# Start-up of the first dense product: input load split into column halves on two queues, first weight tile loaded and cut in four blocks, TensorE order rearranged to match

A Trainium2 kernel in raw Bass, reviewed for correctness before it was run.

## The reference

~~~python
import math
import jax, jax.numpy as jnp
from jax import lax
import numpy as np
D_MODEL = 1024
BATCH = 1
SEQ = 256
DEPTH = 2
N_MIXERS = 4
RMS_EPS = 1e-6
HEAD_DIM = 64
N_BUCKETS = 32
MAX_DISTANCE = 1024
N_BIAS_HEADS = D_MODEL // HEAD_DIM
POOL_WINDOWS = (2, 4, 8, 16)
N_POOL_GROUPS = len(POOL_WINDOWS)
POOL_GROUP = D_MODEL // N_POOL_GROUPS
DIL_PAIRS = ((128, 1), (512, 4), (2048, 16))
DIL_HEADS = D_MODEL // HEAD_DIM
DIFF_HEADS = D_MODEL // (2 * HEAD_DIM)
Q_BLOCK = 128
GQA_Q_HEADS = D_MODEL // HEAD_DIM
GQA_KV_HEADS = 4
GQA_WINDOW = 128
D_FF = 7 * D_MODEL // 2
N_EXPERTS = 8
TOP_K = 2
kernel_name = "hybrid_interleaved_encoder"
def _rmsnorm(x, g):
    xf = x.astype(jnp.float32)
    y = xf * lax.rsqrt(jnp.mean(xf * xf, axis=-1, keepdims=True) + RMS_EPS)
    return (y * g.astype(jnp.float32)).astype(x.dtype)
def _rel_bucket(rel):
    half = N_BUCKETS // 2
    max_exact = half // 2
    n = jnp.abs(rel)
    big = max_exact + (jnp.log(jnp.maximum(n, 1).astype(jnp.float32) / max_exact)
                       / math.log(MAX_DISTANCE / max_exact) * (half - max_exact)).astype(jnp.int32)
    big = jnp.minimum(big, half - 1)
    return jnp.where(rel > 0, half, 0) + jnp.where(n < max_exact, n, big)
def _block_len(length):
    for c in (64, 32, 16, 8):
        if length % c == 0:
            return c
    return length
def _pool_mixer(h, w_in, w_group, scale, w_out):
    b, s, _ = h.shape
    u = (h @ w_in).reshape(b, s, N_POOL_GROUPS, POOL_GROUP)
    cs = jnp.cumsum(u.astype(jnp.float32), axis=1)
    cs = jnp.concatenate([jnp.zeros_like(cs[:, :1]), cs], axis=1)
    pos = jnp.arange(s)
    pooled = []
    for g, w in enumerate(POOL_WINDOWS):
        lo = jnp.clip(pos - w // 2, 0, s)
        hi = jnp.clip(pos + (w - w // 2), 0, s)
        cnt = (hi - lo).astype(jnp.float32)
        pooled.append((cs[:, hi, g] - cs[:, lo, g]) / cnt[None, :, None])
    pooled = jnp.stack(pooled, axis=2).astype(u.dtype)
    mixed = pooled - u
    y = jnp.einsum('bsgc,gcd->bsgd', mixed, w_group).reshape(b, s, -1) * scale
    return y @ w_out
def _strided_band_attention(q, k, v, dil, half, rel_bias):
    b, s, h, c = q.shape
    L = s // dil
    qb = _block_len(L)
    nb = L // qb
    kb = qb + 2 * half
    def split(t):
        return t.reshape(b, L, dil, h, c).transpose(0, 2, 3, 1, 4)
    qs, ks, vs = split(q), split(k), split(v)
    pad = ((0, 0), (0, 0), (0, 0), (half, half), (0, 0))
    idx = jnp.arange(nb)[:, None] * qb + jnp.arange(kb)[None, :]
    kw = jnp.pad(ks, pad)[:, :, :, idx]
    vw = jnp.pad(vs, pad)[:, :, :, idx]
    qr = qs.reshape(b, dil, h, nb, qb, c)
    logits = jnp.einsum('brhnqc,brhnkc->brhnqk', qr, kw).astype(jnp.float32) * (c ** -0.5)
    rel = jnp.arange(kb)[None, :] - half - jnp.arange(qb)[:, None]
    kpos = idx - half
    valid = (jnp.abs(rel) <= half)[None] & ((kpos >= 0) & (kpos < L))[:, None, :]
    bias = rel_bias[_rel_bucket(rel * dil)].astype(jnp.float32).transpose(2, 0, 1)
    logits = jnp.where(valid, logits + bias[:, None], -jnp.inf)
    lse = jax.nn.logsumexp(logits, axis=-1)
    p = jnp.exp(logits - lse[..., None]).astype(v.dtype)
    o = jnp.einsum('brhnqk,brhnkc->brhnqc', p, vw)
    o = o.reshape(b, dil, h, L, c).transpose(0, 3, 1, 2, 4).reshape(b, s, h, c)
    lse = lse.reshape(b, dil, h, L).transpose(0, 3, 1, 2).reshape(b, s, h)
    return o, lse
def _dilated_mixer(hn, w_in, w_out, rel_bias):
    b, s, _ = hn.shape
    n_groups = len(DIL_PAIRS)
    qkv = (hn @ w_in).reshape(b, s, n_groups, 3, DIL_HEADS, HEAD_DIM)
    outs, lses = [], []
    for g, (win, dil) in enumerate(DIL_PAIRS):
        o, lse = _strided_band_attention(qkv[:, :, g, 0], qkv[:, :, g, 1], qkv[:, :, g, 2],
                                         dil, win // (2 * dil), rel_bias)
        outs.append(o)
        lses.append(lse)
    wts = jax.nn.softmax(jnp.stack(lses, axis=0), axis=0)
    o = jnp.sum(jnp.stack(outs, axis=0) * wts[..., None].astype(hn.dtype), axis=0)
    return o.reshape(b, s, -1) @ w_out
def _diff_mixer(hn, w_in, lam_vecs, subln, w_out, rel_bias, layer):
    b, s, d = hn.shape
    qkv = hn @ w_in
    q = qkv[..., :d].reshape(b, s, DIFF_HEADS, 2, HEAD_DIM)
    k = qkv[..., d:2 * d].reshape(b, s, DIFF_HEADS, 2, HEAD_DIM)
    v = qkv[..., 2 * d:].reshape(b, s, DIFF_HEADS, 2 * HEAD_DIM)
    lam_init = 0.8 - 0.6 * math.exp(-0.3 * layer)
    lv = lam_vecs.astype(jnp.float32)
    lam = jnp.exp(jnp.sum(lv[0] * lv[1])) - jnp.exp(jnp.sum(lv[2] * lv[3])) + lam_init
    scale = HEAD_DIM ** -0.5
    nq = s // Q_BLOCK
    qblocks = jnp.moveaxis(q.reshape(b, nq, Q_BLOCK, DIFF_HEADS, 2, HEAD_DIM), 1, 0)
    kpos = jnp.arange(s)
    def one_block(args):
        qblk, n = args
        rel = kpos[None, :] - (n * Q_BLOCK + jnp.arange(Q_BLOCK))[:, None]
        bias = rel_bias[_rel_bucket(rel)].astype(jnp.float32)
        bias = bias.reshape(Q_BLOCK, s, DIFF_HEADS, 2).transpose(2, 3, 0, 1)
        logits = jnp.einsum('bqhjc,bkhjc->bhjqk', qblk, k).astype(jnp.float32) * scale + bias
        p = jax.nn.softmax(logits, axis=-1)
        a = (p[:, :, 0] - lam * p[:, :, 1]).astype(v.dtype)
        return jnp.einsum('bhqk,bkhc->bqhc', a, v)
    o = lax.map(one_block, (qblocks, jnp.arange(nq)))
    o = jnp.moveaxis(o, 0, 1).reshape(b, s, DIFF_HEADS, 2 * HEAD_DIM)
    o = _rmsnorm(o, subln) * (1.0 - lam_init)
    return o.reshape(b, s, d) @ w_out
def _window_mixer(hn, w_in, sink, w_out, rel_bias):
    b, s, _ = hn.shape
    grp = GQA_Q_HEADS // GQA_KV_HEADS
    W = GQA_WINDOW
    nqc = GQA_Q_HEADS * HEAD_DIM
    nkc = GQA_KV_HEADS * HEAD_DIM
    qkv = hn @ w_in
    q = qkv[..., :nqc].reshape(b, s, GQA_KV_HEADS, grp, HEAD_DIM)
    k = qkv[..., nqc:nqc + nkc].reshape(b, s, GQA_KV_HEADS, HEAD_DIM)
    v = qkv[..., nqc + nkc:].reshape(b, s, GQA_KV_HEADS, HEAD_DIM)
    nb = s // W
    kb = 3 * W
    idx = jnp.arange(nb)[:, None] * W + jnp.arange(kb)[None, :]
    pad = ((0, 0), (W, W), (0, 0), (0, 0))
    kw = jnp.pad(k, pad)[:, idx]
    vw = jnp.pad(v, pad)[:, idx]
    qr = q.reshape(b, nb, W, GQA_KV_HEADS, grp, HEAD_DIM)
    logits = jnp.einsum('bnqhgc,bnjhc->bnhgqj', qr, kw).astype(jnp.float32) * (HEAD_DIM ** -0.5)
    rel = jnp.arange(kb)[None, :] - W - jnp.arange(W)[:, None]
    kpos = idx - W
    valid = (jnp.abs(rel) <= W)[None] & ((kpos >= 0) & (kpos < s))[:, None, :]
    bias = rel_bias[_rel_bucket(rel)].astype(jnp.float32).transpose(2, 0, 1)
    bias = bias.reshape(GQA_KV_HEADS, grp, W, kb)
    logits = jnp.where(valid[:, None, None], logits + bias, -jnp.inf)
    sk = sink.astype(jnp.float32).reshape(GQA_KV_HEADS, grp)[:, :, None, None]
    m = jnp.maximum(jnp.max(logits, axis=-1, keepdims=True), sk)
    e = jnp.exp(logits - m)
    p = e / (jnp.sum(e, axis=-1, keepdims=True) + jnp.exp(sk - m))
    o = jnp.einsum('bnhgqj,bnjhc->bnqhgc', p.astype(v.dtype), vw)
    return o.reshape(b, s, -1) @ w_out
def _swiglu(h, w_gate_up, w_down):
    gu = h @ w_gate_up
    g, u = gu[..., :D_FF], gu[..., D_FF:]
    return (jax.nn.silu(g) * u) @ w_down
def _moe(h, router, w_gate_up, w_down):
    logits = (h @ router).astype(jnp.float32)
    top_v, top_i = lax.top_k(logits, TOP_K)
    gates = jax.nn.softmax(top_v, axis=-1)
    gate_full = jnp.sum(jax.nn.one_hot(top_i, N_EXPERTS, dtype=jnp.float32) * gates[..., None], axis=-2)
    gate_full = gate_full.astype(h.dtype)
    y = jnp.zeros_like(h)
    for e in range(N_EXPERTS):
        y = y + gate_full[..., e:e + 1] * _swiglu(h, w_gate_up[e], w_down[e])
    return y
def setup_inputs(seed: int = 0) -> dict:
    key = jax.random.key(seed)
    ks = jax.random.split(key, 24)
    f32 = jnp.float32
    def nrm(k, shape, scale):
        return jax.random.normal(k, shape, f32) * scale
    n_a = len(range(0, DEPTH, N_MIXERS))
    n_b = len(range(1, DEPTH, N_MIXERS))
    n_c = len(range(2, DEPTH, N_MIXERS))
    n_d = len(range(3, DEPTH, N_MIXERS))
    n_f = len(range(0, DEPTH, 2))
    n_m = len(range(1, DEPTH, 2))
    D = D_MODEL
    n_dil = len(DIL_PAIRS)
    gqa_cols = (GQA_Q_HEADS + 2 * GQA_KV_HEADS) * HEAD_DIM
    return {
        "x": nrm(ks[0], (BATCH, SEQ, D), 1.0),
        "rel_bias": nrm(ks[1], (N_BUCKETS, N_BIAS_HEADS), 0.5),
        "norm_mix": 1.0 + nrm(ks[2], (DEPTH, D), 0.1),
        "norm_ffn": 1.0 + nrm(ks[3], (DEPTH, D), 0.1),
        "norm_final": 1.0 + nrm(ks[4], (D,), 0.1),
        "a_w_in": nrm(ks[5], (n_a, D, D), D ** -0.5),
        "a_w_group": nrm(ks[6], (n_a, N_POOL_GROUPS, POOL_GROUP, POOL_GROUP), POOL_GROUP ** -0.5),
        "a_scale": 1.0 + nrm(ks[7], (n_a, D), 0.1),
        "a_w_out": nrm(ks[8], (n_a, D, D), D ** -0.5),
        "b_w_in": nrm(ks[9], (n_b, D, n_dil * 3 * DIL_HEADS * HEAD_DIM), D ** -0.5),
        "b_w_out": nrm(ks[10], (n_b, DIL_HEADS * HEAD_DIM, D), (DIL_HEADS * HEAD_DIM) ** -0.5),
        "c_w_in": nrm(ks[11], (n_c, D, 3 * D), D ** -0.5),
        "c_lambda": nrm(ks[12], (n_c, 4, HEAD_DIM), 0.1),
        "c_subln": 1.0 + nrm(ks[13], (n_c, 2 * HEAD_DIM), 0.1),
        "c_w_out": nrm(ks[14], (n_c, D, D), D ** -0.5),
        "d_w_in": nrm(ks[15], (n_d, D, gqa_cols), D ** -0.5),
        "d_sink": nrm(ks[16], (n_d, GQA_Q_HEADS), 1.0),
        "d_w_out": nrm(ks[17], (n_d, GQA_Q_HEADS * HEAD_DIM, D), (GQA_Q_HEADS * HEAD_DIM) ** -0.5),
        "f_w_gate_up": nrm(ks[18], (n_f, D, 2 * D_FF), D ** -0.5),
        "f_w_down": nrm(ks[19], (n_f, D_FF, D), D_FF ** -0.5),
        "m_router": nrm(ks[20], (n_m, D, N_EXPERTS), D ** -0.5),
        "m_w_gate_up": nrm(ks[21], (n_m, N_EXPERTS, D, 2 * D_FF), D ** -0.5),
        "m_w_down": nrm(ks[22], (n_m, N_EXPERTS, D_FF, D), D_FF ** -0.5),
    }
def reference(x, rel_bias, norm_mix, norm_ffn, norm_final,
              a_w_in, a_w_group, a_scale, a_w_out,
              b_w_in, b_w_out,
              c_w_in, c_lambda, c_subln, c_w_out,
              d_w_in, d_sink, d_w_out,
              f_w_gate_up, f_w_down,
              m_router, m_w_gate_up, m_w_down):
    for i in range(DEPTH):
        mixer = i % N_MIXERS
        slot = i // N_MIXERS
        hn = _rmsnorm(x, norm_mix[i])
        if mixer == 0:
            y = _pool_mixer(hn, a_w_in[slot], a_w_group[slot], a_scale[slot], a_w_out[slot])
        elif mixer == 1:
            y = _dilated_mixer(hn, b_w_in[slot], b_w_out[slot], rel_bias)
        elif mixer == 2:
            y = _diff_mixer(hn, c_w_in[slot], c_lambda[slot], c_subln[slot], c_w_out[slot], rel_bias, i)
        else:
            y = _window_mixer(hn, d_w_in[slot], d_sink[slot], d_w_out[slot], rel_bias)
        x = x + y
        hn = _rmsnorm(x, norm_ffn[i])
        if i % 2 == 0:
            y = _swiglu(hn, f_w_gate_up[i // 2], f_w_down[i // 2])
        else:
            y = _moe(hn, m_router[i // 2], m_w_gate_up[i // 2], m_w_down[i // 2])
        x = x + y
    return _rmsnorm(x, norm_final)
_drawn_inputs = setup_inputs
def setup_inputs(seed=0):
    import zlib
    import numpy as np
    out = dict(_drawn_inputs(seed))
    spreads = {}
    factors = {}
    for name, (base, spread) in spreads.items():
        noise = np.random.default_rng([zlib.crc32(name.encode()), seed]).standard_normal(out[name].shape)
        drawn = base * np.exp(spread * noise) if base else spread * noise
        out[name] = __import__('jax').numpy.asarray(drawn.astype(out[name].dtype))
    for name, factor in factors.items():
        out[name] = (out[name] * factor).astype(out[name].dtype)
    return out
~~~

## The kernel before

This version passed the check below.

Parts that the change does not touch are left out, as marked.

~~~python
from contextlib import ExitStack
import concourse.bass as bass
from concourse import mybir
P = 128
RAW = 7
CUT = 3
D = 1024
S = 256
NT = S // P
KD = D // P
FF = 3584
KF = FF // P
SLABS = FF // 512
HD = 64
HEADS = 16
HH = HEADS // 2
E = 8
CAP = 128
OVER = (2 * S) // (CAP + 1)
ITEMS = E + OVER
EPS = 1e-6
SHIFT = 1000.0
BIG = 1.0e30
ALU = mybir.AluOpType
ACT = mybir.ActivationFunctionType
# ... lines 26 to 29 left out
T_IN = 0
T_GROUP = 4
T_OUT = 5
T_FFN = 9
DOWN = 4 * SLABS
DT = KF // 4
FFN_TILES = DOWN + 2 * DT
T_ATT = T_FFN + FFN_TILES
HALF_TILES = 20
T_MOE = T_ATT + 2 * HALF_TILES
PAIRS0 = SLABS * NT
def encoder(nc, x_in, rel_bias, gains_t, norm_ffn, norm_final, a_w_in, a_w_group, a_scale, a_w_out,
            b_w_in, b_w_out, f_w_gate_up, f_w_down, m_router, m_w_gate_up, m_w_down,
            c_ident, c_pool, c_bucket, c_band, c_class, c_tri, c_iota, out):
    with ExitStack() as ctx:
        sem = lambda name: ctx.enter_context(nc.semaphore(name))
        psum = lambda name: ctx.enter_context(nc.psum_tensor(name, [P, 512], F32))
        arena_bytes = (nc.sbuf_usable_end - nc.sbuf_base - 64) // 64 * 64
        arena = ctx.enter_context(nc.sbuf_tensor("arena", [P, arena_bytes // 4], F32))
# ... lines 49 to 100 left out
        mixTl = place("mixTl", [KD, S], F32R)
        yTh = place("yTh", [KD, S], F32R)
        yTl = place("yTl", [KD, S], F32R)
        bucket = place("bucket", [512], F32, parts=32)
# ... lines 105 to 122 left out
        eTh = place("eTh", [KD, P], F32R)
        eTl = place("eTl", [KD, P], F32R)
        at_h = top[0]
        squares = place("squares", [NT, D], F32)
        top[0] = at_h
        hTh = place("hTh", [KF, P], F32R)
        hTl = place("hTl", [KF, P], F32R)
        mbuf = place("mbuf", [2, 512], F32)
        msilu, mh = mbuf[:, 0], mbuf[:, 1]
        yh = place("yh", [D], F32R)
        yl = place("yl", [D], F32R)
        sel = place("sel", [NT, P], F32R)
        selT = place("selT", [NT, P], F32R)
        tiny = place("tiny", [16, 16], F32)
        scrap = place("scrap", [2 + 5 * OVER, E], F32)
        idx = place("idx", [NT, 8], U32)
        G, U, T, X, Y0, Y1, S0, S1 = (psum(n) for n in ("bG", "bU", "bT", "bX", "bY0", "bY1", "bS0", "bS1"))
        toep_dram = nc.dram_tensor("toeplitz", (HEADS, 512), F32, kind="Internal").ap()
        x_in_done = sem("x_in_done")
        spare_zero = sem("spare_zero")
        c_in = [sem(f"const{i}") for i in range(13)]
        raw_full = [sem(f"raw_full{i}") for i in range(RAW)]
        hi_done, lo_done, tile_used = sem("hi_done"), sem("lo_done"), sem("tile_used")
        chain = sem("chain")
        ms_done, std_done, hn_done = sem("ms_done"), sem("std_done"), sem("hn_done")
        rstd_done, x_sum, sq_done = sem("rstd_done"), sem("x_sum"), sem("sq_done")
        rdiag_done, rcols_psum, rcols_done = sem("rdiag_done"), sem("rcols_psum"), sem("rcols_done")
        tx_psum, tx_hi, tx_lo = sem("tx_psum"), sem("tx_hi"), sem("tx_lo")
        u_act, u_dve = sem("u_act"), sem("u_dve")
        mix_psum, mix_hi, mix_lo = sem("mix_psum"), sem("mix_hi"), sem("mix_lo")
        grp_psum, grp_hi, grp_lo = sem("grp_psum"), sem("grp_hi"), sem("grp_lo")
        toep_psum, toep_sb, toep_out = sem("toep_psum"), sem("toep_sb"), sem("toep_out")
        silu_done, h_ready = sem("silu_done"), sem("h_ready")
        ht_psum, ht_hi, ht_lo = sem("ht_psum"), sem("ht_hi"), sem("ht_lo")
        pj_act, pj_dve = sem("pj_act"), sem("pj_dve")
        rev_full = [sem("rev_full0"), sem("rev_full1")]
        bias_ready = sem("bias_ready")
# ... lines 160 to 170 left out
        y_hi, y_lo, sc_psum, x_added = sem("y_hi"), sem("y_lo"), sem("sc_psum"), sem("x_added")
        x_final, out_ready, stored = sem("x_final"), [sem("out_ready0"), sem("out_ready1")], sem("stored")
        C_IDENT, C_GAINT, C_BUCKET, C_RELB, C_POOL, C_SCALE, C_BAND, C_CLASS, C_TRI, C_IOTA, C_ROUTER, C_GAIN3, C_GAIN4 = range(13)
        CONST = [
            (ident[:], c_ident), (gainT[:], gains_t), (bucket[:], c_bucket), (relb[:], rel_bias),
# ... lines 176 to 181 left out
        def ffn_tile(gate_up, down, t):
            if t < DOWN:
                j, part, kh = t // 4, t % 4 // 2, t % 2
                c = part * FF + j * 512
                return gate_up[kh * 512:kh * 512 + 512, c:c + 512]
            n, kh = divmod(t - DOWN, DT)
            return down[kh * 512:kh * 512 + 512, n * 512:n * 512 + 512]
        def tile_source(t):
            if t < T_GROUP:
                return a_w_in[0][t % 2 * 512:t % 2 * 512 + 512, t // 2 * 512:t // 2 * 512 + 512]
            if t < T_FFN:
                t -= T_OUT
                return a_w_out[0][t % 2 * 512:t % 2 * 512 + 512, t // 2 * 512:t // 2 * 512 + 512]
            if t < T_ATT:
                return ffn_tile(f_w_gate_up[0], f_w_down[0], t - T_FFN)
            if t < T_MOE:
                half, s = divmod(t - T_ATT, HALF_TILES)
                if s < 18:
                    c = s // 2 * 1024 + half * 512
                    return b_w_in[0][s % 2 * 512:s % 2 * 512 + 512, c:c + 512]
                return b_w_out[0][half * 512:half * 512 + 512, (s - 18) * 512:(s - 17) * 512]
            return ffn_tile(m_w_gate_up[0, 0], m_w_down[0, 0], t - T_MOE)
        def make_hi(act, t, item=0):
            act.wait_ge(raw_full[t % RAW], item * (16 * (FFN_TILES // RAW)) + 16 * (t // RAW + 1))
            if t >= CUT:
                act.wait_ge(tile_used, item * FFN_TILES + t - CUT + 1)
            nc.scalar.activation(whi[:, t % CUT], raw[:, t % RAW], ACT.Copy).then_inc(hi_done, 1)
        def make_lo(dve, t, item=0):
            dve.wait_ge(hi_done, item * FFN_TILES + t + 1)
            if t >= CUT:
                dve.wait_ge(tile_used, item * FFN_TILES + t - CUT + 1)
            nc.vector.tensor_tensor(wlo[:, t % CUT], raw[:, t % RAW], whi[:, t % CUT].bitcast(F32),
                                    ALU.subtract).then_inc(lo_done, 1)
        def wblk(t, b):
            s = t % CUT
            return whi[:, s, b * 512:b * 512 + 512], wlo[:, s, b * 512:b * 512 + 512]
        def mm3(pe, dst, a, b, start, stop):
            pe.matmul(dst, a[0], b[0], start=start, stop=False)
            pe.matmul(dst, a[1], b[0], start=False, stop=False)
            return pe.matmul(dst, a[0], b[1], start=False, stop=stop)
        def tok(h, l, kb, tb):
            return h[:, kb, tb * P:tb * P + P], l[:, kb, tb * P:tb * P + P]
        sets = (G, U, Y0, Y1), (T, X, S0, S1)
        tbanks = T, X, S1
        def score_banks(p, odd):
            return ((Y0, Y1), (T, X))[odd] if p == 0 else ((G, U), (Y0, Y1))[odd]
        block = ctx.enter_context(nc.Block())
        @block.sync
        def _(sp):
            for a in range(4):
                sp.dma_start(x[a % 2 * 64:a % 2 * 64 + 64, a // 2, :],
                             x_in[0].rearrange("(m a) d -> a m d", a=4)[a]).then_inc(x_in_done, 16)
            def load(t, item=0, src=None):
                if t >= RAW:
                    sp.wait_ge(lo_done, item * FFN_TILES + t - RAW + 1)
                if t == T_GROUP:
                    dst = raw[:, t % RAW].rearrange("p (b n) -> p b n", n=256)
                    src = a_w_group[0].rearrange("g (c p) n -> p (g c) n", p=P)
                else:
                    dst = raw[:, t % RAW].rearrange("p (k n) -> p k n", n=512)
                    src = (tile_source(t) if src is None else src).rearrange("(k p) n -> p k n", p=P)
                sp.dma_start(dst, src).then_inc(raw_full[t % RAW], 16)
            def load_rev(c):
                if c == 0:
                    sp.wait_ge(toep_out, 16)
                    sp.wait_ge(x_sum, 4)
                if c >= 2:
                    sp.wait_ge(bias_ready, 2 * (c - 1))
                for a in range(4):
                    src = bass.AP(toep_dram.tensor, 2 * c * 512 + a, [[4, 64], [512, 2], [1, S]])
                    sp.dma_start(biasrev[a % 2 * 64:a % 2 * 64 + 64, c % 2, a // 2], src).then_inc(rev_full[c % 2], 16)
            for t in range(T_MOE + CUT):
                load(t)
                for half in range(2):
                    t0 = T_ATT + half * HALF_TILES
                    for late in range(2):
                        if t == t0 + RAW + CUT + 6 * late:
                            load_rev(4 * half + 2 * late)
                            load_rev(4 * half + 2 * late + 1)
            def item_tiles(i, e, e_next=None):
                gu, dn = m_w_gate_up[0, bass.ds(e, 1)], m_w_down[0, bass.ds(e, 1)]
                gu, dn = gu.rearrange("o k n -> (o k) n"), dn.rearrange("o k n -> (o k) n")
                for t in range(CUT, FFN_TILES):
                    load(T_MOE + t, i, ffn_tile(gu, dn, t))
                if e_next is None:
                    return
                gu = m_w_gate_up[0, bass.ds(e_next, 1)].rearrange("o k n -> (o k) n")
                for t in range(CUT):
                    load(T_MOE + FFN_TILES + t, i, ffn_tile(gu, dn, t))
            with sp.Fori(0, E - 1) as i:
                item_tiles(i, i, i + 1)
            sp.wait_ge(ids_ready, 2)
            n_last = sp.value_load(ids[0:1, 0:1], min_val=E - 1, max_val=ITEMS - 1)
            with sp.Fori(E - 1, ITEMS - 1) as i:
                with sp.If(i < n_last):
                    e = sp.value_load(ids[0:1, bass.ds(i - (E - 2), 1)], min_val=0, max_val=E - 1)
                    e_next = sp.value_load(ids[0:1, bass.ds(i - (E - 3), 1)], min_val=0, max_val=E - 1)
                    item_tiles(i, e, e_next)
                with sp.Else():
                    sp.nop()
            item_tiles(n_last, sp.value_load(ids[0:1, bass.ds(n_last - (E - 2), 1)], min_val=0, max_val=E - 1))
            for a in range(4):
                if a % 2 == 0:
                    sp.wait_ge(out_ready[a // 2], 1)
                sp.dma_start(out[0].rearrange("(m a) d -> a m d", a=4)[a],
                             hn[a % 2 * 64:a % 2 * 64 + 64, a // 2, :]).then_inc(stored, 16)
            sp.wait_ge(stored, 64)
        @block.gpsimd
        def _(pool):
            nc.gpsimd.memset(mixTh[:, 0:4].bitcast(F32), 0.0).then_inc(spare_zero, 1)
            pool.wait_ge(c_in[C_BAND], 16)
            pool.wait_ge(c_in[C_CLASS], 16)
            per_part = 2 * 2 * 2 * S
            for h in range(HEADS):
# ... lines 296 to 300 left out
                for qt in range(2):
                    base = ((c % 2 * 2 + qt) * 2 + h % 2) * S + S - 1
                    rev = lambda a0, na: bass.AP(biasrev[:].tensor, base - a0, [[per_part, P], [-1, na], [-4, 64]])
                    to = bias[:, h % 4, qt]
                    nc.gpsimd.tensor_tensor(to[:, 0:S].rearrange("p (a m) -> p a m", a=4), rev(0, 4),
# ... lines 306 to 309 left out
                            classes[:, g].rearrange("p (a m) -> p a m", a=2), ALU.add)
                last.then_inc(bias_ready, 1)
            pool.wait_ge(x_sum, 8)
            pool.wait_ge(c_in[C_GAIN3], 16)
            for tb in range(NT):
                nc.gpsimd.tensor_tensor(hn[:, tb], x[:, tb], gain[:, 0], ALU.mult).then_inc(hn_done, 1)
            for t in (selT, yh, yl):
                last = nc.gpsimd.memset(t[:].bitcast(F32), 0.0)
            last.then_inc(y_lo, 1)
            pool.wait_ge(x_final, 1)
            pool.wait_ge(c_in[C_GAIN4], 16)
            nc.gpsimd.tensor_tensor(hn[:, 1], x[:, 1], gain[:, 1], ALU.mult).then_inc(hn_done, 1)
        @block.tensor
        def _(pe):
            def tile_ready(t, item=0):
                pe.wait_ge(lo_done, item * FFN_TILES + t + 1)
            def turn_x(n, kh):
                if n == 0:
                    pe.wait_ge(x_in_done, 64)
                else:
                    pe.wait_ge(x_sum, (2, 4, 8)[n - 1] - 1 + kh)
                for b, bank in ((0, G), (1, U)) if kh == 0 else ((2, T), (3, X)):
                    for kk in range(2):
                        for tb in range(NT):
                            mm = pe.transpose(bank[:, kk * S + tb * P:kk * S + tb * P + P],
                                              x[:, tb, (2 * b + kk) * P:(2 * b + kk + 1) * P], ident[:])
                    mm.then_inc(tx_psum, 1)
            def dense(t0, xh, xl, kbs, banks, after=(), amid=None):
                done = 0
                for n, ks in enumerate(kbs):
                    tile_ready(t0 + n)
                    for tb in range(NT):
                        if amid is not None and n == 0 and tb == 1:
                            amid()
                        for b, kb in enumerate(ks):
                            mm = mm3(pe, banks[tb][:], tok(xh, xl, kb, tb), wblk(t0 + n, b),
                                     start=done + b == 0, stop=n == len(kbs) - 1 and b == len(ks) - 1)
                    done += len(ks)
                    mm.then_inc(tile_used, 1)
                    if n < len(after):
                        after[n]()
            KH = [range(0, 4), range(4, 8)]
            def spare(count, rows, cols):
                for _ in range(count):
                    pe.matmul(S1[:], rows, cols.rearrange("p k s -> p (k s)"), start=True, stop=True)
            pe.wait_ge(spare_zero, 2)
            spare(14, yTh[:, 0, 0:P], mixTh[:, 0:2])
            pe.wait_ge(c_in[C_IDENT], 16)
            turn_x(0, 0)
            turn_x(0, 1)
            spare(5, yTh[:, 0, 0:P], mixTh[:, 0:2])
            spare(5, yTh[:, 1, P:2 * P], mixTh[:, 2:4])
            spare(5, mixTh[:, 0, 0:P], mixTh[:, 2:4])
            pe.wait_ge(tx_lo, 2)
            dense(T_IN, xTh, xTl, KH, (G, U), [lambda: pe.wait_ge(tx_lo, 4)])
            pe.wait_ge(c_in[C_BUCKET], 16)
            pe.wait_ge(c_in[C_RELB], 16)
            pe.matmul(S0[0:HEADS, :], relb[:], bucket[:], start=True, stop=True).then_inc(toep_psum, 1)
            dense(T_IN + 2, xTh, xTl, KH, (Y0, Y1))
            pe.wait_ge(u_act, 2)
            pe.wait_ge(u_dve, 2)
            pe.wait_ge(c_in[C_POOL], 16)
            pe.wait_ge(toep_sb, 1)
            for b, bank in enumerate((T, X, S0, S1)):
                for kk in range(2):
                    cb = 2 * b + kk
                    for tb in range(NT):
                        mm = pe.matmul(bank[:, kk * S:kk * S + S], u[:, tb, cb * P:cb * P + P],
                                       poolM[:, tb, cb // 2, :], start=tb == 0, stop=tb == NT - 1)
                mm.then_inc(mix_psum, 1)
            tile_ready(T_GROUP)
            for g, bank in enumerate((G, U, Y0, Y1)):
                pe.wait_ge(mix_lo, g + 1)
                for db in range(2):
                    for cb in range(2):
                        c = g * 512 + cb * S + db * P
                        w = whi[:, T_GROUP % CUT, c:c + P], wlo[:, T_GROUP % CUT, c:c + P]
                        r = mixTh[:, 2 * g + cb, :], mixTl[:, 2 * g + cb, :]
                        mm = mm3(pe, bank[:, db * S:db * S + S], w, r, start=cb == 0, stop=cb == 1)
                mm.then_inc(*((tile_used, 1) if g == 3 else (grp_psum, 1)))
            pe.wait_ge(grp_lo, 2)
            dense(T_OUT, yTh, yTl, KH, (T, X), [lambda: pe.wait_ge(grp_lo, 4)])
            dense(T_OUT + 2, yTh, yTl, KH, (Y0, Y1), [lambda: turn_x(1, 0)])
            pe.wait_ge(tx_lo, 6)
            def turn_hidden(j, width, src, ready):
                pe.wait_ge(h_ready, ready)
# ... lines 396 to 399 left out
            for j in range(SLABS):
# ... lines 401 to 403 left out
                if j == 0:
                    dense(t, xTh, xTl, KH, (G, S0), [lambda: pe.wait_ge(tx_lo, 8)], amid=lambda: turn_x(1, 1))
                else:
                    dense(t, xTh, xTl, KH, (G, S0))
# ... lines 408 to 414 left out
            for n in range(2):
                for qn, ks in enumerate(down):
# ... lines 417 to 422 left out
                    for tb in range(NT):
                        for b, kb in enumerate(ks):
                            mm = mm3(pe, acc[n][tb][:], (dTh[:, kb, tb], dTl[:, kb, tb]), wblk(t, b),
                                     start=kb == 0, stop=kb == KF - 1)
                    mm.then_inc(tile_used, 1)
                    if n == 0 and qn == 0:
                        turn_hidden(SLABS - 1, NT, lambda tb: dh[:, tb], NT * SLABS)
                    if n == 1 and qn == DT - 2:
                        turn_x(2, 0)
            pe.wait_ge(tx_lo, 10)
            def slab_read(n):
                if n % 3 == 2:
# ... lines 435 to 437 left out
            for half in range(2):
# ... lines 439 to 462 left out
                for s in range(9):
# ... lines 464 to 469 left out
                    if half == 1 and s == 0:
                        pe.wait_ge(x_sum, 5)
                    if s % 3 == 2:
                        dense(t0 + 2 * s, xTh, xTl, KH, banks, [lambda: scores(0)] if s == 8 else ())
                        continue
                    for kh in range(2):
                        tile_ready(t0 + 2 * s + kh)
                        for cb in range(4):
                            if n == 0 and kh == 0 and cb == 2:
                                turn_x(2, 1)
                            if half == 1 and s == 0 and kh == 0 and cb == 2:
                                pe.wait_ge(x_sum, 6)
                            if n == 0 and kh == 1 and cb == 2:
                                pe.wait_ge(rdiag_done, 1)
# ... lines 484 to 486 left out
                            for b in range(4):
                                kb = 4 * kh + b
                                h_, l_ = wblk(t0 + 2 * s + kh, b)
                                mm = mm3(pe, banks[cb][:, 0:S], (h_[:, cb * P:cb * P + P], l_[:, cb * P:cb * P + P]),
                                         (xTh[:, kb], xTl[:, kb]), start=kb == 0, stop=kb == KD - 1)
                        mm.then_inc(tile_used, 1)
                        if n == 0 and kh == 0:
                            pe.wait_ge(tx_lo, 12)
                for p in range(HH // 2):
                    pair = half * 4 + p
# ... lines 497 to 532 left out
                project(0, 0, [3])
                project(0, 1, [3]).then_inc(tile_used, 1)
                project(1, 1, range(4))
                if half == 1:
                    turn_x(3, 0)
                project(1, 0, [3]).then_inc(tile_used, 1)
            spare(6, oTh[:, 0, 0:P], oTh[:, 2:4])
            turn_x(3, 1)
            spare(2, oTh[:, 0, 0:P], oTh[:, 2:4])
            pe.wait_ge(rt_lo, 1)
            pe.wait_ge(tx_lo, 14)
            for kb in range(KD):
                if kb == KD // 2:
                    pe.wait_ge(tx_lo, 16)
                mm = mm3(pe, Y0[0:E, 0:S], (routh[:, kb], routl[:, kb]), (xTh[:, kb], xTl[:, kb]),
                         start=kb == 0, stop=kb == KD - 1)
# ... lines 549 to 577 left out
            def spread(n, count):
# ... lines 579 to 584 left out
                mm.then_inc(sc_psum, 1)
            def item_body(i, last=False):
                pe.wait_ge(ga_sb, i * 4 + 3)
                def product(t, xh, xl, ks, bank, stop):
                    tile_ready(T_MOE + t, i)
                    for b, kb in enumerate(ks):
                        mm = mm3(pe, bank[:], (xh[:, kb], xl[:, kb]), wblk(T_MOE + t, b), start=kb == 0,
                                 stop=stop and b == len(ks) - 1)
                    mm.then_inc(tile_used, 1)
                for j in range(SLABS):
                    if j >= 1:
# ... lines 596 to 611 left out
                for n in range(2):
                    for qn, ks in enumerate(down):
                        if n == 0 and qn == 0:
                            pe.wait_ge(ht_lo, i * SLABS + PAIRS0 + SLABS - 1)
# ... lines 616 to 618 left out
                        if n == 0 and qn == 0:
                            turn_hidden(SLABS - 1, 1, lambda tb: mh, i * SLABS + PAIRS0 + SLABS)
                        if n == 1 and qn == 1:
                            pe.wait_ge(selT_ready, i + 1)
# ... lines 623 to 633 left out
            item_body(n_last, last=True)
            pe.wait_ge(y_hi, n_last * 2 + 2)
            pe.wait_ge(x_added, n_last * 2 + 3)
            for part, y in enumerate((yh, yl)):
                if part == 1:
                    pe.wait_ge(y_lo, n_last * 2 + 3)
                for tb in (1, 0):
                    mm = pe.matmul((S0, S1)[tb][:], selT[:, tb], y[:, 512:D], start=part == 0, stop=part == 1)
            mm.then_inc(sc_psum, 1)
        @block.scalar
        def _(act):
            def load_const(ns):
                for n in ns:
                    act.dma_start(*CONST[n]).then_inc(c_in[n], 16)
            def copy(dst, src, s, scale=1.0):
                return nc.scalar.activation(dst, src, ACT.Copy, scale=scale).then_inc(s, 1)
            def root(n):
                nc.scalar.activation(small[:, 9:10], ident[:, 0:1], ACT.Sqrt)
                act.wait_ge(*((x_in_done, 64) if n == 0 else (x_final, 1) if n == 4 else (x_sum, (2, 4, 8)[n - 1])))
                nc.scalar.activation((hn, squares)[n >= 3][:, 1], x[:, 1], ACT.Square, accum_out=ss[:, 1:2]).then_inc(sq_done, 1)
                act.wait_ge(ms_done, n + 1)
                nc.scalar.activation(std, ms, ACT.Sqrt).then_inc(std_done, 1)
            def cut_x(n, kh):
                for b, bank in ((0, G), (1, U)) if kh == 0 else ((2, T), (3, X)):
                    act.wait_ge(tx_psum, 4 * n + b + 1)
                    for kk in range(2):
                        kb = 2 * b + kk
                        last = nc.scalar.activation(xTh[:, kb], bank[:, kk * S:kk * S + S], ACT.Copy,
                                                    scale=gainT[:, n, kb:kb + 1])
                    last.then_inc(tx_hi, 1)
            def ahead(t):
                make_hi(act, t + CUT)
            load_const((C_IDENT, C_GAINT))
            act.wait_ge(c_in[C_IDENT], 16)
            act.wait_ge(c_in[C_GAINT], 16)
            nc.scalar.activation(small[:, 8:9], gainT[:, 0, 0:1], ACT.Copy)
            cut_x(0, 0)
            load_const((C_BUCKET, C_RELB, C_SCALE))
            make_hi(act, 0)
            cut_x(0, 1)
            for t in range(1, CUT):
                make_hi(act, t)
            load_const((C_POOL,))
            root(0)
            act.wait_ge(rstd_done, 1)
            for n in range(2):
                ahead(2 * n)
                act.wait_ge(tile_used, 2 * n + 2)
                copy(u[:, 0, n * 512:n * 512 + 512], ((G, Y0)[n])[:], u_act, scale=rstd[:, 0:1])
                ahead(2 * n + 1)
                if n == 0:
                    act.wait_ge(toep_psum, 1)
                    copy(toep[:], S0[0:HEADS, :], toep_sb, scale=-1.0)
            for b, bank in enumerate((T, X, S0, S1)):
                act.wait_ge(mix_psum, b + 1)
                copy(mixTh[:, 2 * b:2 * b + 2, :].rearrange("p k s -> p (k s)"), bank[:], mix_hi)
            act.wait_ge(toep_sb, 1)
            act.dma_start(toep_dram, toep[:]).then_inc(toep_out, 16)
            act.wait_ge(c_in[C_SCALE], 16)
            for g, bank in enumerate((G, U, Y0, Y1)):
                if g < 3:
                    act.wait_ge(grp_psum, g + 1)
                else:
                    act.wait_ge(tile_used, T_GROUP + 1)
                for db in range(2):
                    last = nc.scalar.activation(yTh[:, 2 * g + db, :], bank[:, db * S:db * S + S], ACT.Copy,
                                                scale=scaleT[:, 2 * g + db:2 * g + db + 1])
                last.then_inc(grp_hi, 1)
            load_const((C_BAND, C_CLASS, C_TRI, C_IOTA, C_ROUTER))
            for t in range(T_GROUP, T_OUT + 3):
                ahead(t)
# ... lines 705 to 710 left out
            for j in range(SLABS):
                t = T_FFN + 4 * j
                ahead(t)
                for tb in range(NT):
                    act.wait_ge(tile_used, t + 2)
                    if j >= 1:
                        act.wait_ge(h_ready, NT * j)
# ... lines 718 to 739 left out
            for half in range(2):
# ... lines 741 to 747 left out
                for s in range(9):
# ... lines 749 to 752 left out
                    if s % 3 == 2:
                        act.wait_ge(tile_used, t0 + 2 * s + 2)
                        for tb in range(NT):
                            last = nc.scalar.activation(v[:, tb, s // 3], sets[s % 2][tb][:], ACT.Copy,
# ... lines 757 to 799 left out
            n_last = act.value_load(ids[0:1, 0:1], min_val=E - 1, max_val=ITEMS - 1)
            def item_body(i, last=False):
                nc.scalar.activation(small[:, 10:11], ident[:, 0:1], ACT.Silu)
                def ahead(t):
# ... lines 804 to 808 left out
                def y_cut(n):
                    act.wait_ge(tile_used, i * FFN_TILES + T_MOE + DOWN + DT * n + DT)
                    copy(yh[:, n * 512:n * 512 + 512], (Y0, Y1)[n][:], y_hi)
                for j in range(SLABS):
                    ahead(4 * j)
                    act.wait_ge(tile_used, i * FFN_TILES + T_MOE + 4 * j + 2)
                    act.wait_ge(h_ready, i * SLABS + PAIRS0 + j)
                    nc.scalar.activation(msilu, G[:], ACT.Silu).then_inc(silu_done, 1)
# ... lines 817 to 845 left out
        def _(dve):
            links, sums = [0], [0]
            def link(ins):
                links[0] += 1
                ins.then_inc(chain, 1)
                dve.wait_ge(chain, links[0])
            def stats(n, between=lambda: None):
                link(nc.vector.tensor_tensor_reduce((hn, squares)[n >= 3][:, 0], x[:, 0], x[:, 0], 1.0, 0.0, ALU.mult, ALU.add,
                                                    accum_out=ss[:, 0:1]))
# ... lines 855 to 860 left out
            def lo(dst, src, hi, s):
                return nc.vector.tensor_tensor(dst, src, hi.bitcast(F32), ALU.subtract).then_inc(s, 1)
            def cut_x(n, kh):
                for b, bank in ((0, G), (1, U)) if kh == 0 else ((2, T), (3, X)):
                    dve.wait_ge(tx_hi, 4 * n + b + 1)
                    for kk in range(2):
                        kb = 2 * b + kk
                        last = nc.vector.scalar_tensor_tensor(xTl[:, kb], bank[:, kk * S:kk * S + S], gainT[:, n, kb:kb + 1],
                                                              xTh[:, kb].bitcast(F32), ALU.mult, ALU.subtract)
                    last.then_inc(tx_lo, 1)
            def ahead(t):
                make_lo(dve, t + CUT)
            def add_x(n, banks):
                for tb in range(NT):
                    sl = x[:, tb, n * 512:n * 512 + 512]
                    last = nc.vector.tensor_tensor(sl, banks[tb][:], sl, ALU.add)
                last.then_inc(x_sum, 1)
                sums[0] += 1
                dve.wait_ge(x_sum, sums[0])
            nc.vector.memset(yTh[:, 0:2].bitcast(F32), 0.0).then_inc(spare_zero, 1)
            cut_x(0, 0)
            make_lo(dve, 0)
            cut_x(0, 1)
            for t in range(1, CUT):
                make_lo(dve, t)
            dve.wait_ge(x_in_done, 64)
            stats(0)
            for n in range(2):
                ahead(2 * n)
                dve.wait_ge(tile_used, 2 * n + 2)
                nc.vector.tensor_scalar(u[:, 1, n * 512:n * 512 + 512], ((U, Y1)[n])[:], rstd[:, 1:2], None,
                                        ALU.mult).then_inc(u_dve, 1)
                ahead(2 * n + 1)
            for b, bank in enumerate((T, X, S0, S1)):
                dve.wait_ge(mix_hi, b + 1)
                f = lambda t: t[:, 2 * b:2 * b + 2, :].rearrange("p k s -> p (k s)")
                lo(f(mixTl), bank[:], f(mixTh), mix_lo)
            for g, bank in enumerate((G, U, Y0, Y1)):
                dve.wait_ge(grp_hi, g + 1)
                for db in range(2):
                    last = nc.vector.scalar_tensor_tensor(
                        yTl[:, 2 * g + db], bank[:, db * S:db * S + S], scaleT[:, 2 * g + db:2 * g + db + 1],
                        yTh[:, 2 * g + db].bitcast(F32), ALU.mult, ALU.subtract)
                last.then_inc(grp_lo, 1)
            for t in range(T_GROUP, T_OUT + 2):
# ... lines 906 to 908 left out
            cut_x(1, 0)
            dve.wait_ge(tile_used, T_FFN)
            add_x(1, (Y0, Y1))
            cut_x(1, 1)
            ahead(T_OUT + 3)
            stats(1)
            for j in range(SLABS):
# ... lines 916 to 923 left out
                ahead(t + 2)
                dve.wait_ge(tile_used, t + 4)
                for tb in range(NT):
                    dve.wait_ge(silu_done, NT * j + tb + 1)
# ... lines 928 to 932 left out
            for t in range(DOWN, FFN_TILES):
# ... lines 934 to 942 left out
                if t == FFN_TILES - 2:
                    cut_x(2, 0)
            dve.wait_ge(tile_used, T_ATT)
            add_x(1, (S0, S1))
            cut_x(2, 1)
# ... lines 948 to 954 left out
            for half in range(2):
                t0 = T_ATT + half * HALF_TILES
                for s in range(9):
# ... lines 958 to 963 left out
                    if kind < 2:
                        dve.wait_ge(tile_used, t0 + 2 * s + 2)
                        for cb in range(4):
                            last = nc.vector.scalar_tensor_tensor((q, k)[kind][:, g, cb], sets[s % 2][cb][:, 0:S],
# ... lines 968 to 1003 left out
                cut_o(HH // 2 - 1)
                dve.wait_ge(tile_used, t0 + 19)
                add_x(0, (G, U))
                if half == 0:
                    ahead(t0 + 18)
                dve.wait_ge(tile_used, t0 + 20)
                add_x(1, (Y0, Y1))
                if half == 0:
# ... lines 1012 to 1027 left out
            link(last)
            nc.vector.tensor_tensor(gap[:, 0:2], two(best)[:, :, 1], two(best)[:, :, 0], ALU.subtract).then_inc(gap_done, 1)
            for tb in range(NT):
                last = nc.vector.max_index(idx[:, tb], best[:, tb * 8:tb * 8 + 8], logs[:, tb * 8:tb * 8 + 8])
# ... lines 1032 to 1041 left out
            def tokens_cut(tb):
                dve.wait_ge(hnh_done, tb + 1)
                nc.vector.scalar_tensor_tensor(hnl[:, tb], hn[:, tb], rstd[:, tb:tb + 1], hnh[:, tb].bitcast(F32),
                                               ALU.mult, ALU.subtract).then_inc(hnl_done, 1)
            dve.wait_ge(rank_psum, 1)
            nc.vector.tensor_copy(places[:, 0:E], Y1[:, 0:E])
# ... lines 1048 to 1108 left out
            def add_item(n, count, column):
# ... lines 1110 to 1115 left out
                last.then_inc(x_added, 1)
            def item_body(i, last=False):
                def ahead(t):
                    if not last or t + CUT < FFN_TILES:
# ... lines 1120 to 1128 left out
                for j in range(SLABS):
# ... lines 1130 to 1138 left out
                    ahead(4 * j + 2)
                    dve.wait_ge(tile_used, i * FFN_TILES + T_MOE + 4 * j + 4)
                    dve.wait_ge(silu_done, i * SLABS + PAIRS0 + j + 1)
                    dve.wait_ge(ht_psum, i * SLABS + PAIRS0 + j)
# ... lines 1143 to 1162 left out
            for tb in (1, 0):
                sl = x[:, tb, 512:D]
                nc.vector.scalar_tensor_tensor(sl, (S0, S1)[tb][:], gate_item[:, tb, bass.ds(n_last + 1, 1)], sl,
                                               ALU.mult, ALU.add).then_inc(x_final, 1)
            dve.wait_ge(x_final, 2)
            stats(4)
            dve.wait_ge(c_in[C_GAIN4], 16)
# ... lines 1170 to 1194 left out
_INS = ["x", "rel_bias", "gains_t", "norm_ffn", "norm_final", "a_w_in", "a_w_group", "a_scale", "a_w_out",
        "b_w_in", "b_w_out", "f_w_gate_up", "f_w_down", "m_router", "m_w_gate_up", "m_w_down"]
def kernel(**inputs):
# ... lines 1198 to 1208 left out
    for name, a in data.items():
        arrays[f"in_{name}_dram"] = a
        args.append(nc.dram_tensor(f"in_{name}_dram", a.shape, _mybir.dt.from_np(a.dtype), kind="ExternalInput").ap())
    args.append(nc.dram_tensor("out_0_dram", (1, S, D), _mybir.dt.float32, kind="ExternalOutput").ap())
# ... lines 1213 to 1216 left out
~~~

## The change

The change shortens the time before the first real matmul. The input `x` arrives in two column halves, part of it on the ScalarE queue, so that the first transposes need only half the data. Weight tile 0 is loaded, cut into high and low parts, and multiplied in four 128-row blocks, each with its own signal, and the second half of the transposes is placed between those blocks. The slot counters are adjusted because tile 0 no longer signals `raw_full[0]`.

~~~diff
--- before.py
+++ after.py
@@ -137,9 +137,10 @@
         scrap = place("scrap", [2 + 5 * OVER, E], F32)
         idx = place("idx", [NT, 8], U32)
         G, U, T, X, Y0, Y1, S0, S1 = (psum(n) for n in ("bG", "bU", "bT", "bX", "bY0", "bY1", "bS0", "bS1"))
         toep_dram = nc.dram_tensor("toeplitz", (HEADS, 512), F32, kind="Internal").ap()
-        x_in_done = sem("x_in_done")
+        x_in_done = [sem("x_in_done0"), sem("x_in_done1")]
+        first_full, first_hi, first_lo = [sem(f"first_full{b}") for b in range(4)], sem("first_hi"), sem("first_lo")
         spare_zero = sem("spare_zero")
         c_in = [sem(f"const{i}") for i in range(13)]
         raw_full = [sem(f"raw_full{i}") for i in range(RAW)]
         hi_done, lo_done, tile_used = sem("hi_done"), sem("lo_done"), sem("tile_used")
@@ -200,10 +201,14 @@
                     c = s // 2 * 1024 + half * 512
                     return b_w_in[0][s % 2 * 512:s % 2 * 512 + 512, c:c + 512]
                 return b_w_out[0][half * 512:half * 512 + 512, (s - 18) * 512:(s - 17) * 512]
             return ffn_tile(m_w_gate_up[0, 0], m_w_down[0, 0], t - T_MOE)
+        def load_x(engine, a, kh):
+            sl = slice(kh * 512, kh * 512 + 512)
+            engine.dma_start(x[a % 2 * 64:a % 2 * 64 + 64, a // 2, sl],
+                             x_in[0].rearrange("(m a) d -> a m d", a=4)[a][:, sl]).then_inc(x_in_done[kh], 16)
         def make_hi(act, t, item=0):
-            act.wait_ge(raw_full[t % RAW], item * (16 * (FFN_TILES // RAW)) + 16 * (t // RAW + 1))
+            act.wait_ge(raw_full[t % RAW], item * (16 * (FFN_TILES // RAW)) + 16 * ((t - 1) // RAW + 1))
             if t >= CUT:
                 act.wait_ge(tile_used, item * FFN_TILES + t - CUT + 1)
             nc.scalar.activation(whi[:, t % CUT], raw[:, t % RAW], ACT.Copy).then_inc(hi_done, 1)
         def make_lo(dve, t, item=0):
@@ -227,11 +232,15 @@
             return ((Y0, Y1), (T, X))[odd] if p == 0 else ((G, U), (Y0, Y1))[odd]
         block = ctx.enter_context(nc.Block())
         @block.sync
         def _(sp):
+            for a in range(2):
+                load_x(sp, a, 0)
+            for b in range(4):
+                sp.dma_start(raw[:, 0, b * 512:b * 512 + 512],
+                             tile_source(0)[b * P:b * P + P, :]).then_inc(first_full[b], 16)
             for a in range(4):
-                sp.dma_start(x[a % 2 * 64:a % 2 * 64 + 64, a // 2, :],
-                             x_in[0].rearrange("(m a) d -> a m d", a=4)[a]).then_inc(x_in_done, 16)
+                load_x(sp, a, 1)
             def load(t, item=0, src=None):
                 if t >= RAW:
                     sp.wait_ge(lo_done, item * FFN_TILES + t - RAW + 1)
                 if t == T_GROUP:
@@ -249,9 +258,9 @@
                     sp.wait_ge(bias_ready, 2 * (c - 1))
                 for a in range(4):
                     src = bass.AP(toep_dram.tensor, 2 * c * 512 + a, [[4, 64], [512, 2], [1, S]])
                     sp.dma_start(biasrev[a % 2 * 64:a % 2 * 64 + 64, c % 2, a // 2], src).then_inc(rev_full[c % 2], 16)
-            for t in range(T_MOE + CUT):
+            for t in range(1, T_MOE + CUT):
                 load(t)
                 for half in range(2):
                     t0 = T_ATT + half * HALF_TILES
                     for late in range(2):
@@ -324,9 +333,9 @@
             def tile_ready(t, item=0):
                 pe.wait_ge(lo_done, item * FFN_TILES + t + 1)
             def turn_x(n, kh):
                 if n == 0:
-                    pe.wait_ge(x_in_done, 64)
+                    pe.wait_ge(x_in_done[kh], 64)
                 else:
                     pe.wait_ge(x_sum, (2, 4, 8)[n - 1] - 1 + kh)
                 for b, bank in ((0, G), (1, U)) if kh == 0 else ((2, T), (3, X)):
                     for kk in range(2):
@@ -352,17 +361,26 @@
             def spare(count, rows, cols):
                 for _ in range(count):
                     pe.matmul(S1[:], rows, cols.rearrange("p k s -> p (k s)"), start=True, stop=True)
             pe.wait_ge(spare_zero, 2)
-            spare(14, yTh[:, 0, 0:P], mixTh[:, 0:2])
+            spare(16, yTh[:, 0, 0:P], mixTh[:, 0:2])
             pe.wait_ge(c_in[C_IDENT], 16)
             turn_x(0, 0)
-            turn_x(0, 1)
-            spare(5, yTh[:, 0, 0:P], mixTh[:, 0:2])
-            spare(5, yTh[:, 1, P:2 * P], mixTh[:, 2:4])
-            spare(5, mixTh[:, 0, 0:P], mixTh[:, 2:4])
+            spare(6, yTh[:, 0, 0:P], mixTh[:, 0:2])
             pe.wait_ge(tx_lo, 2)
-            dense(T_IN, xTh, xTl, KH, (G, U), [lambda: pe.wait_ge(tx_lo, 4)])
+            for b in range(4):
+                pe.wait_ge(*((first_lo, b + 1) if b < 3 else (lo_done, 1)))
+                for tb, bank in enumerate((G, U)):
+                    mm = mm3(pe, bank[:], tok(xTh, xTl, b, tb), wblk(0, b), start=b == 0, stop=False)
+                if b == 2:
+                    turn_x(0, 1)
+            mm.then_inc(tile_used, 1)
+            pe.wait_ge(tx_lo, 4)
+            tile_ready(1)
+            for tb, bank in enumerate((G, U)):
+                for b in range(4):
+                    mm = mm3(pe, bank[:], tok(xTh, xTl, 4 + b, tb), wblk(1, b), start=False, stop=b == 3)
+            mm.then_inc(tile_used, 1)
             pe.wait_ge(c_in[C_BUCKET], 16)
             pe.wait_ge(c_in[C_RELB], 16)
             pe.matmul(S0[0:HEADS, :], relb[:], bucket[:], start=True, stop=True).then_inc(toep_psum, 1)
             dense(T_IN + 2, xTh, xTl, KH, (Y0, Y1))
@@ -648,9 +666,11 @@
             def copy(dst, src, s, scale=1.0):
                 return nc.scalar.activation(dst, src, ACT.Copy, scale=scale).then_inc(s, 1)
             def root(n):
                 nc.scalar.activation(small[:, 9:10], ident[:, 0:1], ACT.Sqrt)
-                act.wait_ge(*((x_in_done, 64) if n == 0 else (x_final, 1) if n == 4 else (x_sum, (2, 4, 8)[n - 1])))
+                if n == 0:
+                    act.wait_ge(x_in_done[0], 64)
+                act.wait_ge(*((x_in_done[1], 64) if n == 0 else (x_final, 1) if n == 4 else (x_sum, (2, 4, 8)[n - 1])))
                 nc.scalar.activation((hn, squares)[n >= 3][:, 1], x[:, 1], ACT.Square, accum_out=ss[:, 1:2]).then_inc(sq_done, 1)
                 act.wait_ge(ms_done, n + 1)
                 nc.scalar.activation(std, ms, ACT.Sqrt).then_inc(std_done, 1)
             def cut_x(n, kh):
@@ -662,15 +682,21 @@
                                                     scale=gainT[:, n, kb:kb + 1])
                     last.then_inc(tx_hi, 1)
             def ahead(t):
                 make_hi(act, t + CUT)
-            load_const((C_IDENT, C_GAINT))
+            load_const((C_IDENT,))
+            for a in range(2, 4):
+                load_x(act, a, 0)
+            load_const((C_GAINT,))
             act.wait_ge(c_in[C_IDENT], 16)
             act.wait_ge(c_in[C_GAINT], 16)
             nc.scalar.activation(small[:, 8:9], gainT[:, 0, 0:1], ACT.Copy)
             cut_x(0, 0)
             load_const((C_BUCKET, C_RELB, C_SCALE))
-            make_hi(act, 0)
+            for b in range(4):
+                act.wait_ge(first_full[b], 16)
+                sl = slice(b * 512, b * 512 + 512)
+                nc.scalar.activation(whi[:, 0, sl], raw[:, 0, sl], ACT.Copy).then_inc(*((first_hi, 1) if b < 3 else (hi_done, 1)))
             cut_x(0, 1)
             for t in range(1, CUT):
                 make_hi(act, t)
             load_const((C_POOL,))
@@ -878,13 +904,18 @@
                 sums[0] += 1
                 dve.wait_ge(x_sum, sums[0])
             nc.vector.memset(yTh[:, 0:2].bitcast(F32), 0.0).then_inc(spare_zero, 1)
             cut_x(0, 0)
-            make_lo(dve, 0)
+            for b in range(4):
+                dve.wait_ge(*((first_hi, b + 1) if b < 3 else (hi_done, 1)))
+                sl = slice(b * 512, b * 512 + 512)
+                nc.vector.tensor_tensor(wlo[:, 0, sl], raw[:, 0, sl], whi[:, 0, sl].bitcast(F32),
+                                        ALU.subtract).then_inc(*((first_lo, 1) if b < 3 else (lo_done, 1)))
             cut_x(0, 1)
             for t in range(1, CUT):
                 make_lo(dve, t)
-            dve.wait_ge(x_in_done, 64)
+            dve.wait_ge(x_in_done[0], 64)
+            dve.wait_ge(x_in_done[1], 64)
             stats(0)
             for n in range(2):
                 ahead(2 * n)
                 dve.wait_ge(tile_used, 2 * n + 2)
~~~

## The check

The check is the build for the chip, then a run in the instruction-level simulator with its race detector on. The run must end, and the outputs must be finite and agree with the reference within bounds. The ways it can end:

A. it passes
B. a data race: two accesses to the same memory (SBUF, PSUM or DRAM) that nothing orders, a PSUM bank conflict among them
C. a semaphore race: a wait that different increments can meet, or an increment or clear that is not ordered with a wait and can change what the wait sees
D. deadlock or hang: instructions wait on each other for ever, whether the build finds the cycle, the simulator stops, or the run times out
E. NaN or inf turns up in an output or on the way
F. wrong values: finite, but they differ from the reference by more than the check allows
G. a read of memory that was never written or still holds another tile's data, or an access out of bounds
H. the build refuses the kernel: no space, an operand or instruction that the hardware rules do not allow, or a check of the builder such as low-precision accumulation
I. the chip stops the program with an error

## The review, before the run

**Count of `raw_full`.** This is the edit with the longest reach. Tile 0 now signals `first_full[b]`, so slot 0 has one increment fewer for the whole run.
- The new wait is `16 * ((t - 1) // RAW + 1)`.
- Slot 0: t=7 gives 16, t=14 gives 32. Tiles 7 and 14 are the first and second increments there.
- Other slots: t=1 gives 16, t=6 gives 16, t=8 gives 32, t=13 gives 32, unchanged from before.
- T_ATT = 9+42 = 51 and T_MOE = 51+40 = 91 = 13·7. Tile 91 waits for 16·13, and tiles 7…91 give 13 increments.
- Each item adds 42 tiles, six per slot, which matches `16 * (FFN_TILES // RAW)`.
- SP now starts at `range(1, T_MOE + CUT)`, so tile 0 is not loaded twice.

**`x_in_done`.** Half 0 gets two DMAs from SP and two from ScalarE, 4·16 = 64. Half 1 gets four from SP, also 64. Every wait is for the full 64, so no subset of increments can meet it, and the mix of queues does not matter. `turn_x(0, 0)` reads column blocks 0–3, which are columns 0–511, exactly half 0. `turn_x(0, 1)` reads 512–1023. The half-1 DMAs still in flight touch disjoint bytes. `root(0)` and the VectorE code before `stats(0)` read whole rows and wait for both halves.

**Tile 0 blocks.** The DMA puts rows `b * P` into `raw[:, 0, b*512…]`, the same layout as `(k p) n -> p k n`.
- ScalarE waits for `first_full[b]`, and VectorE for `first_hi` 1..3 and then `hi_done` 1.
- TensorE waits for `first_lo` 1..3 and then `lo_done` 1.
- Only one engine increments each of these, in order. `hi_done` and `lo_done` still advance by one for tile 0, so all later `t + 1` thresholds hold.

**Reuse of slot 0.** Tile 7 is loaded after `lo_done >= 1`, raised by the last VectorE block. That block follows all four ScalarE reads through `first_hi` and `hi_done`. Tile 3 overwrites `whi` and `wlo` slot 0 after `tile_used >= 1`, which is on the final b=3, tb=1 matmul.

**PSUM.** G and U hold the transposes until `tx_lo >= 2`, then become accumulators.
- `start=b == 0` opens each bank once. Tile 1 uses `start=False, stop=b == 3`.
- Blocks 0..7 accumulate in the same order per bank as before, so the numbers do not change.
- `turn_x(0, 1)` writes T and X while the G and U groups are open. These are other banks, so no written-bits are cleared. The old `amid` hook did the same kind of interleaving.
- T and X are reused by the pool product only after `tx_lo >= 4`, so both readers have finished.
- The spare matmuls write S1, which has no reader yet. They read only the zeroed parts of `yTh` and `mixTh`, guarded by `spare_zero >= 2`.

**Deadlock.** This is the place that deserves the least trust, because `turn_x(0, 1)` now depends on the cuts of tile 0.
- TensorE reaches it after `first_lo >= 3`.
- ScalarE does all four high cuts before `cut_x(0, 1)`, and VectorE does all four low cuts before its own `cut_x(0, 1)`. Neither needs `tx_psum` 3 first.
- After the transposes, TensorE needs `lo_done` 1, which depends only on `first_full[3]`.
- TensorE then needs `tx_lo >= 4` and `lo_done >= 2`, both produced without any further TensorE result.
- ScalarE issues its `x` DMAs before its first wait. SP blocks first at tile 7. There is no cycle.

**`tile_used`.** It is incremented once after the block loop and once after tile 1, giving 2. This is what the `u` copies wait for with `2 * n + 2`. The name `mm` after the loop is the b=3 matmul, since `turn_x` keeps its own.

**Other checks.** Seven more semaphores look affordable. SBUF allocation does not change. Shapes and dtypes of the sliced operands match. The residual risk is a use of `x_in_done` or `raw_full` in lines not shown, or a checker objection to two queues on one semaphore.

Chances: A 0.90, B 0.03, C 0.02, D 0.02, E 0.005, F 0.01, G 0.005, H 0.01, I 0.00.

Forecast: A.

## The result

The version passed the check. It also gave the right result on a Trainium2 chip.

## Why

**Why it holds.** The simulator run with its race detector passed, and so did the chip run. No run with a single part left out is shown. The argument for each place therefore comes from the code, and the small slips below were not run.

**The slot counter.** Tile 0 no longer adds to `raw_full[0]`, and the wait is now `16 * ((t - 1) // RAW + 1)`. With `RAW = 7`, tiles 7, 14 and 21 wait for 16, 32 and 48, which are increments 1, 2 and 3 of slot 0. Tiles 1 to 6 still wait for 16 and tiles 8 to 13 for 32, so the other slots are unchanged. `T_MOE` is 91 = 13·7, and an item adds 42 tiles, six per slot, so the per-item term still fits.

Had the old `t // RAW + 1` stayed, ScalarE would stop at tile 7, waiting for 32 in slot 0, where only 16 had been sent. The next 16 would come from tile 14. SP loads tile 14 only after `lo_done >= 8`, which is tile 7's low cut, and VectorE makes that cut only after ScalarE's high cut of tile 7. That would be a deadlock (not run).

**Order of the cuts and the transposes.**
- On TensorE, the waits for `first_lo` 1 to 3 stand before `turn_x(0, 1)`.
- On ScalarE, the four high cuts stand before `cut_x(0, 1)`.
- On VectorE, the four low cuts stand before its `cut_x(0, 1)`.

So the cuts of the four blocks depend on the DMAs and on the first half only; the matmuls of the last block stand after `turn_x(0, 1)` on TensorE. If ScalarE had `cut_x(0, 1)` before the block loop, it would wait for `tx_psum` 3. TensorE raises that in `turn_x(0, 1)`, which stands after its wait for `first_lo`, and that needs `first_hi` from ScalarE. That would also be a deadlock (not run).

**Input halves.** `turn_x(0, 0)` reads columns 0 to 511 and `turn_x(0, 1)` reads 512 to 1023. These match the two `load_x` halves. Each half has four DMAs of 16, and every wait is for the full 64, so splitting half 0 between SP and ScalarE cannot let a partial count pass. A lower threshold could have passed before the rows of one of the four DMAs had landed (not run).

**Reuse of the tile slots.** SP loads tile 7 over `raw` slot 0 after `lo_done >= 1`, which the fourth VectorE block is the first to raise. VectorE has by then seen `first_hi` 3 and `hi_done` 1, so all ScalarE reads are finished too. Tile 3 replaces `whi` and `wlo` slot 0 after `tile_used >= 1`, which sits on the last matmul of the block loop.

**PSUM.** G and U are free once `tx_lo >= 2`. Each then gets one opening, `start=b == 0`, and tile 1 continues with `start=False, stop=b == 3`. On a chip, copying `start=b == 0` into the second loop would have dropped the contribution of the first 512 weight rows to the product (not run). `turn_x(0, 1)` writes T and X, not the open banks. Per bank, the order of the additions is the same as before, so the rounding has no reason to move.

**What the evidence does not settle.** No timing is shown, so whether the first product really starts earlier is open. It is also open whether the extra wait `act.wait_ge(x_in_done[0], 64)` in `root(0)` is needed. ScalarE had already waited on `tx_psum`, raised after TensorE waited for that half.

## On a chip

The version also gave the right result on a Trainium2 chip, so what is left open about correctness is mainly other inputs and other timings of the DMAs. The Trainium skill's page "DMA: Bandwidth & Descriptors" says that only the full count means that all data has landed, and the code waits for 64 per half and 16 per block of tile 0. A gain in time rests on nothing shown.

## The review in hindsight

The forecast was right. The deciding step was the count of `raw_full`: the review put numbers through the new formula for slot 0 and for the other slots ("Slot 0: t=7 gives 16, t=14 gives 32"), and then carried it to tile 91 and to the items of six tiles per slot. A check of the first few tiles alone would not have covered the loops.

The second deciding step was to list both cutting engines in code order against `turn_x(0, 1)`: "Neither needs `tx_psum` 3 first." That closed the new dependency, which the review had named as the place to trust least. The checks of the full count of 64 and of the single opening of G and U also hold. The residual doubt over lines not shown was reasonable and small.

## What to carry to other kernels

When one item of a ring gets its own signals, recount the ring's semaphore for that slot and for the others, up to the last trip of each loop. When work is moved between parts of a product, write the waits of every engine in code order and check that no engine waits for something placed after a wait on itself. When one load is split over queues that share a semaphore, check that each wait asks for the full sum. When a product is cut into blocks, check that each PSUM bank is opened once in the quadrants that the product writes and that nothing else opens it there in between.
